# A change to a kernel

A Trainium2 kernel in raw Bass. Each change is traced through the code before it is run; then its result is given, and at the end why.

## The inputs

From the reference program:

~~~python
D_MODEL = 1024
BATCH = 1
SEQ = 128
DEPTH = 2
DEC_BATCH = 1
DEC_SEQ = 256
PAST_LEN = 128
GRID_W = 64
HEAD_DIM = 64
ROPE_BASE = 10000.0
QBLOCK = 128
A_HEADS = 8
A_KV_HEADS = 2
WINDOW = 128
B_HEADS = 8
B_DK = 64
B_DV = 64
RET_CHUNK = 128
C_HEADS = 16
NB_ROWS = 8
NB_COLS = 16
D_FF = 2816
N_EXPERTS = 8
TOP_K = 2
D_FF_EXPERT = 2816
N_EVEN = (DEPTH + 1) // 2
N_ODD = DEPTH // 2
EPS = 1e-6
NEG = -1e30
A_Q = A_HEADS * HEAD_DIM
A_KV = A_KV_HEADS * HEAD_DIM
B_QK = B_HEADS * B_DK
B_V = B_HEADS * B_DV
IN_EVEN = A_Q + 2 * A_KV + 2 * B_QK + 2 * B_V
MIX_EVEN = A_Q + B_V
C_W = C_HEADS * HEAD_DIM
kernel_name = 'hybrid_diffusion_prefix_step'
_drawn_inputs = setup_inputs
def setup_inputs(seed: int = 0) -> dict:
    key = jax.random.key(seed)
    ks = jax.random.split(key, 32)
    def nrm(i, shape, scale):
        return jax.random.normal(ks[i], shape, jnp.float32) * scale
    D = D_MODEL
    base = jnp.asarray(np.log(2.0 ** (5 + np.arange(B_HEADS)) - 1.0), jnp.float32)
    return {
        'x_prompt': nrm(0, (BATCH, SEQ, D), 1.0),
        'x_sample': nrm(1, (DEC_BATCH, DEC_SEQ, D), 1.0),
        'cache_a_k': nrm(2, (DEC_BATCH, N_EVEN, PAST_LEN, A_KV_HEADS, HEAD_DIM), 1.0),
        'cache_a_v': nrm(3, (DEC_BATCH, N_EVEN, PAST_LEN, A_KV_HEADS, HEAD_DIM), 1.0),
        'state_ret_fwd': nrm(4, (DEC_BATCH, N_EVEN, B_HEADS, B_DK, B_DV), 1.0),
        'state_ret_bwd': nrm(5, (DEC_BATCH, N_EVEN, B_HEADS, B_DK, B_DV), 1.0),
        'cache_c_k': nrm(6, (DEC_BATCH, N_ODD, PAST_LEN, C_HEADS, HEAD_DIM), 1.0),
        'cache_c_v': nrm(7, (DEC_BATCH, N_ODD, PAST_LEN, C_HEADS, HEAD_DIM), 1.0),
        'c': nrm(8, (DEC_BATCH, D), 1.0),
        'c_ctx': nrm(9, (D,), 1.0),
        'mod_w': nrm(10, (DEPTH, D, 6 * D), D ** -0.5),
        'mod_b': nrm(11, (DEPTH, 6 * D), 0.02),
        'norm1_g': 1.0 + nrm(12, (DEPTH, D), 0.02),
        'norm2_g': 1.0 + nrm(13, (DEPTH, D), 0.02),
        'final_g': 1.0 + nrm(14, (D,), 0.02),
        'ev_w_in': nrm(15, (N_EVEN, D, IN_EVEN), D ** -0.5),
        'ev_w_out': nrm(16, (N_EVEN, MIX_EVEN, D), MIX_EVEN ** -0.5),
        'ev_sink': nrm(17, (N_EVEN, A_HEADS), 0.5),
        'ev_ret_logit_fwd': base + nrm(18, (N_EVEN, B_HEADS), 0.1),
        'ev_ret_logit_bwd': base + nrm(19, (N_EVEN, B_HEADS), 0.1),
        'ev_ffn_w_gu': nrm(20, (N_EVEN, D, 2 * D_FF), D ** -0.5),
        'ev_ffn_w_down': nrm(21, (N_EVEN, D_FF, D), D_FF ** -0.5),
        'od_w_qkv': nrm(22, (N_ODD, D, 3 * C_W), D ** -0.5),
        'od_w_out': nrm(23, (N_ODD, C_W, D), C_W ** -0.5),
        'od_rpb': nrm(24, (N_ODD, C_HEADS, 2 * NB_ROWS - 1, 2 * NB_COLS - 1), 0.1),
        'od_w_router': nrm(25, (N_ODD, D, N_EXPERTS), D ** -0.5),
        'od_moe_w_gu': nrm(26, (N_ODD, N_EXPERTS, D, 2 * D_FF_EXPERT), D ** -0.5),
        'od_moe_w_down': nrm(27, (N_ODD, N_EXPERTS, D_FF_EXPERT, D), D_FF_EXPERT ** -0.5),
    }
def setup_inputs(seed=0):
    import zlib
    import numpy as np
    out = dict(_drawn_inputs(seed))
    spreads = {}
    factors = {'final_g': 7.888, 'ev_sink': 8.0, 'od_rpb': 3.055}
    for name, (base, spread) in spreads.items():
        noise = np.random.default_rng([zlib.crc32(name.encode()), seed]).standard_normal(out[name].shape)
        drawn = base * np.exp(spread * noise) if base else spread * noise
        out[name] = jnp.asarray(drawn.astype(out[name].dtype))
    for name, factor in factors.items():
        out[name] = (out[name] * factor).astype(out[name].dtype)
    return out
~~~

## The kernel

This version passes the check below. Parts that the changes do not touch are left out, as marked.

~~~python
from contextlib import ExitStack
import numpy as np
import concourse.bass as bass
from concourse import mybir
F32 = mybir.dt.float32
F32R = mybir.dt.float32r
I32 = mybir.dt.int32
U32 = mybir.dt.uint32
ALU = mybir.AluOpType
ACT = mybir.ActivationFunctionType
AX = mybir.AxisListType.X
P = 128
D = 1024
KD = D // P
T = 3
# ... lines 16 to 25 left out
FF = 2816
E = 8
# ... lines 28 to 34 left out
FS = 512
NS = -(-FF // FS)
FF_PH = []
# ... lines 38 to 42 left out
GB = FF_PH[-1][2] + FF_PH[-1][3]
DB = FF // P
EB = GB + DB
RM = 11
# ... lines 47 to 53 stand in the diff
MOD_EARLY, MOD_PER = 2, 2
IN_BLOCKS = IN_EVEN * KD // BLK
# ... lines 56 to 70 left out
CONSTS = {}
# ... lines 72 to 77 left out
NCONST = _at
def constants():
    c = np.zeros((P, NCONST), np.float32)
    def put(name, a):
        o, n = CONSTS[name]
        c[:, o:o + n] = np.asarray(a, np.float64).reshape(P, n)
    i = np.arange(P)
    put("ident", np.eye(P))
    put("ones", np.ones((P, P)))
# ... lines 87 to 93 stand in the diff
            sel[:, r, m] = 1
    put("sel", sel.reshape(P, 4 * P))
    nf = DH // 4
    inv = 10000.0 ** (-np.arange(nf, dtype=np.float32) / np.float32(nf))
# ... lines 98 to 111 left out
    put("decay_at", np.tile(np.concatenate([i + 1, P - i]), (P, 1)))
# ... lines 113 to 119 left out
def build(nc, a, outs):
    (x_prompt, x_sample, cache_a_k, cache_a_v, st_f, st_b, cache_c_k, cache_c_v, c_in, c_ctx, mod_w, mod_b,
     norm1_g, norm2_g, final_g, w_in, w_out0, sink, lg_f, lg_b, w_gu, w_down, w_qkv, w_out1, rpb, w_router,
# ... lines 123 to 129 stand in the diff
            return ctx.enter_context(nc.semaphore(name))
        top = [0]
        def sb(name, shape, dt=F32, at=None):
            n = 4 * int(np.prod(shape[1:]))
            n = (n + 31) // 32 * 32
            o = top[0] if at is None else at
            h = nc.alloc_sbuf_tensor_at(name, shape, dt, offset=o)
            if at is None:
                top[0] = o + n
            return h
        first = ctx.enter_context(nc.sbuf_tensor("first", [P, 16], F32))
# ... lines 141 to 147 left out
        hT_hi = sb("hT_hi", [P, KD, T * P], F32R)
        eT_lo = sb("eT_lo", [P, KD, P], F32R, at=top[0])
        hT_lo = sb("hT_lo", [P, KD, T * P], F32R)
        mrow = sb("mrow", [P, D])
# ... lines 152 to 159 stand in the diff
        region = top[0]
        top[0] = region
        h = sb("h", [P, T, D])
        act_at = top[0]
        acc = sb("acc", [P, T, D])
# ... lines 165 to 171 left out
        oF = sb("oF", [P, DB, OV])
# ... lines 173 to 183 stand in the diff
        moe_top = top[0] + 4 * BLK
        top[0] = act_at + 12 * 1024
        wr = sb("wr", [P, KD, E])
        wr_hi = sb("wr_hi", [P, KD, E], F32R)
# ... lines 188 to 192 left out
        m1 = sb("m1", [P, T, E])
        m2 = sb("m2", [P, T, E])
        msk = sb("msk", [P, T, E])
        rt = sb("rt", [P, 8, T])
        om = sb("om", [P, 2, T, E])
        ow = sb("ow", [P, T, E])
        orf = sb("orf", [P, 2, T])
# ... lines 200 to 224 left out
        more = sb("more", [P, NCONST - CONSTS["ropec"][0]])
# ... lines 226 to 238 left out
        up = sb("up", [P, 2, 4, DH])
# ... lines 240 to 261 left out
        ps = ctx.enter_context(nc.psum_tensor("ps", [P, 8, 512], F32))
# ... lines 263 to 266 left out
        ident = cst("ident")
# ... lines 268 to 296 left out
        gate_ps = sem("gate_ps")
        gate_ev = sem("gate_ev")
        tin_ps = sem("tin_ps")
# ... lines 300 to 351 left out
        ft_ps = sem("ft_ps")
# ... lines 353 to 360 stand in the diff
        e_fhi = sem("e_fhi")
        e_flo = sem("e_flo")
        go_ps = sem("go_ps")
# ... lines 364 to 378 stand in the diff
        x_sg = sem("x_sg")
        x_gu = sem("x_gu")
# ... lines 381 to 390 stand in the diff
        rt_v = sem("rt_v")
# ... lines 392 to 406 stand in the diff
        def slot_r(b):
            return b % RAW
        def conv_hi(act, b, n=None, loads=None):
# ... lines 410 to 412 left out
            nc.scalar.activation(whi[:, r, :], rawb[:, s, :], ACT.Copy).then_inc(hi_done, 1)
# ... lines 414 to 478 left out
        TURN[GB + 3] = NS - 1
        def turned_at(b, nt):
            return [(TURN[b], t) for t in range(min(nt, 2)) if b in TURN] + \
# ... lines 482 to 491 stand in the diff
        block = ctx.enter_context(nc.Block())
# ... lines 493 to 551 left out
        def _(pool):
# ... lines 553 to 622 left out
            for d, dst in enumerate((new_f, new_b)):
                for u in range(2):
# ... lines 625 to 630 stand in the diff
            oc = CONSTS["cmask"][0]
# ... lines 632 to 647 left out
            for i in range(8):
# ... lines 649 to 655 left out
                nc.gpsimd.tensor_tensor(v, bmr[:, i % 2, :, :, ::-1], m, ALU.add).then_inc(bm_ok, 1)
            pool.dma_start(new_c_k[0, 0].rearrange("t h d -> t (h d)"), proj1[:, 0, C_W:2 * C_W]).then_inc(stored, 16)
            pool.dma_start(new_c_v[0, 0].rearrange("t h d -> t (h d)"), proj1[:, 0, 2 * C_W:]).then_inc(stored, 16)
            norm_rows(3)
# ... lines 660 to 681 stand in the diff
                pool.dma_start(dst, h[:, t, :]).then_inc(stored, 16)
            pool.wait_ge(stored, 16 * 11)
        @block.tensor
        def _(pe):
# ... lines 686 to 950 left out
            def gather(half):
                for c in range(4):
                    k = 4 * half + c
                    for m in range(T):
                        mm = nc.tensor.matmul(ps[:, 6 + half, c * P:(c + 1) * P], h[:, m, k * P:(k + 1) * P],
                                              oh[:, m, 0:P], start=(m == 0), stop=(m == T - 1))
                return mm
            def gather_over():
                for k in range(KD):
                    for m in range(T):
# ... lines 961 to 991 stand in the diff
                    if more:
                        if s:
                            pe.wait_ge(e_fhi, e * NS + s)
# ... lines 995 to 1011 stand in the diff
                for s, g, j0, nb, o, n in FF_PH:
                    rows = BLK // n
                    for i in range(nb):
                        b = j0 + i
                        begin(b)
                        for kk in range(rows):
                            k = i * rows + kk
                            if k == 0 and s:
                                pe.wait_ge(e_gu if g else e_sg, e * NS + s)
                            mm = mm3(ps[:, g, 0:n], eT_hi[:, k, :], eT_lo[:, k, :], moe_cols(whi, b, n)[:, kk, :],
                                     moe_cols(wlo, b, n)[:, kk, :], k == 0, k == KD - 1)
                        if more:
# ... lines 1024 to 1026 left out
                            if g and s and not i:
                                pe.wait_ge(e_fhi, e * NS + s)
                            for kk in range(rows):
                                k = i * rows + kk
                                for q in range(GROUPS[n]):
                                    c = kk * n + q * P
                                    mm = nc.tensor.matmul(ps[q * OV:(q + 1) * OV, 2 + g, 0:P], oT[:, k, :],
                                                          moe_raw(b)[:, c:c + P], start=(k == 0), stop=(k == KD - 1))
                        mm.then_inc(pe_used, 1)
                for j in range(DB):
                    b = GB + j
# ... lines 1038 to 1043 stand in the diff
                    for half in range(2):
                        mm = mm3(ps[:, 4 + half, :], eF_hi[:, j, :], eF_lo[:, j, :], w_hi[:, half, :], w_lo[:, half, :],
                                 j == 0, j == DB - 1)
                    if more:
                        for q in range(4):
                            mm = nc.tensor.matmul(ps[q * OV:(q + 1) * OV, 2, 0:2 * P], oF[:, j, :],
                                                  moe_raw(b)[:, q * 2 * P:(q + 1) * 2 * P], start=(j == 0),
                                                  stop=(j == DB - 1))
                    mm.then_inc(pe_used, 1)
# ... lines 1053 to 1067 stand in the diff
                        b = j0 + i
                        pe.wait_ge(x_lo, at(EB, b + 1 + RAW))
# ... lines 1070 to 1074 left out
                        mm.then_inc(x_pe, 1)
                    if g:
                        pe.wait_ge(x_gu, at(NS, s + 1))
                        for c in range(n // P):
                            mm = nc.tensor.transpose(ps[:, 6, c * P:(c + 1) * P], eg[:, c * P:(c + 1) * P], ident)
                        mm.then_inc(x_ft, 1)
                        pe.wait_ge(x_flo, at(NS, s + 1))
                for j in range(DB):
                    b = GB + j
                    pe.wait_ge(x_lo, at(EB, b + 1 + RAW))
                    for half in range(2):
                        c = slice(512 * half, 512 * (half + 1))
# ... lines 1087 to 1097 stand in the diff
            pe.wait_ge(cs_lo, 1)
# ... lines 1099 to 1147 left out
                    mm = nc.tensor.matmul(ps[:, 3 + t, 0:E], cst("before") if m == t else cst("ones"), msk[:, m, :],
                                          start=(m == 0), stop=(m == t))
# ... lines 1150 to 1152 left out
            pe.wait_ge(routed, 1)
            pe.wait_ge(oh_v, 1)
            for half in range(2):
                gather(half).then_inc(ga_ps, 1)
            for e in range(E):
                n_tok = pe.value_load(counts[0:1, e:e + 1], min_val=0, max_val=T * P)
                with pe.If(n_tok < P + 1):
# ... lines 1160 to 1178 stand in the diff
                            extra(e, p)
                    pe.nop()
        @block.scalar
        def _(act):
# ... lines 1183 to 1329 left out
            def gathered(half, n):
                act.wait_ge(ga_ps, n)
                nc.scalar.activation(eT_hi[:, 4 * half:4 * half + 4, :],
                                     ps[:, 6 + half, :].rearrange("p (k n) -> p k n", n=P), ACT.Copy).then_inc(ga_hi, 1)
            def take_over(e):
                act.wait_ge(pe_used, B_MOE + HL + e * EB)
                if e > 1:
                    act.wait_ge(yo_out, 64 * (e - 1))
# ... lines 1338 to 1344 stand in the diff
                        moe_hi(act, ahead_moe[0])
# ... lines 1346 to 1348 left out
                act.wait_ge(go_ps, e + 1)
                nc.scalar.activation(oT[:, :, :], ps[:, 3, 2 * P:4 * P].rearrange("p (k n) -> p k n", n=OV), ACT.Copy)\
                    .then_inc(go_ev, 1)
                for b in range(EB):
                    conv(e * EB + b + HL)
                    if b in TURN:
                        s, n = TURN[b], WIDTH[TURN[b]]
                        act.wait_ge(e_ft, e * NS + s + 1)
                        nc.scalar.activation(oF[:, 4 * s:4 * s + n // P, :],
                                             ps[:, 3, P:P + GROUPS[n] * OV].rearrange("p (c m) -> p c m", m=OV), ACT.Copy)
                        nc.scalar.activation(eF_hi[:, 4 * s:4 * s + n // P, :],
                                             ps[:, 6 + s % 2, 0:n].rearrange("p (c m) -> p c m", m=P),
                                             ACT.Copy).then_inc(e_fhi, 1)
                    if b in G_END:
                        s, n = G_END[b], WIDTH[G_END[b]]
# ... lines 1364 to 1375 stand in the diff
                def at(n, v):
                    return e * (XT * n) + p * n + v
                gu = kn(moe_gu[0, bass.ds(e, 1)].rearrange("e d n -> (e d) n"))
# ... lines 1379 to 1381 left out
                def load(b):
                    act.wait_ge(x_lo, at(EB, b + 1))
# ... lines 1384 to 1391 left out
                for half in range(2):
# ... lines 1393 to 1400 stand in the diff
                    nc.scalar.activation(whi[:, b % HL, :], rawb[:, b % RAW, :], ACT.Copy).then_inc(x_hi, 1)
                    if b + RAW < EB:
                        load(b + RAW)
                for s, g, j0, nb, o, n in FF_PH:
                    for b in range(j0, j0 + nb):
                        conv(b)
                    act.wait_ge(x_pe, at(EB, j0 + nb + HL))
                    if not g:
                        nc.scalar.activation(eg[:, 0:n], ps[:, 0, 0:n], ACT.Silu).then_inc(x_sg, 1)
                    else:
                        act.wait_ge(x_ft, at(NS, s + 1))
                        nc.scalar.activation(eF_hi[:, 4 * s:4 * s + n // P, :],
                                             ps[:, 6, 0:n].rearrange("p (c m) -> p c m", m=P), ACT.Copy).then_inc(x_fhi, 1)
# ... lines 1414 to 1420 stand in the diff
            act.wait_ge(cs_zero, 1)
            nc.scalar.activation(cs_by_k[:, :, 0:2], ccol[:, :].rearrange("p (a k) -> p k a", a=2), ACT.Copy).then_inc(cs_hi, 1)
# ... lines 1423 to 1459 left out
            nc.scalar.activation(wr_hi[:, :, :], wr[:, :, :], ACT.Copy).then_inc(wr_v, 1)
            act.wait_ge(rt_v, 1)
            nc.scalar.activation(rt[:, 1, :], rt[:, 0, :], ACT.Exp).then_inc(rt_a, 1)
# ... lines 1463 to 1467 left out
            act.wait_ge(routed, 1)
            for half in range(2):
# ... lines 1470 to 1487 stand in the diff
                                act.sem_inc(s, 16 * EB // RAW)
                    with act.Else():
# ... lines 1490 to 1495 stand in the diff
            chain = Chain(dve, dch)
            def scale_rows(n):
                dve.wait_ge(g_in, 16 * (n + 1))
                dve.wait_ge(m_in, 96 * (n + 1))
                nc.vector.tensor_tensor(mrow[96:102, :], mrow[32:38, :], gbc[32:38, :], ALU.mult).then_inc(mg_v, 1)
            def split_rows(n):
                dve.wait_ge(mr_h, n + 1)
                nc.vector.tensor_tensor(mr_lo[:, :], mrow[:, :], mr_hi[:, :].bitcast(F32), ALU.subtract).then_inc(mr_l, 1)
            def norm_rows(n):
                dve.wait_ge(nsq, T * (n + 1))
                nc.vector.tensor_scalar(st[:, 3:6], st[:, 0:3], 1.0 / D, EPS, ALU.mult, ALU.add).then_inc(nms, 1)
# ... lines 1507 to 1741 left out
            def one_hot(e):
                for m in range(T):
                    ins = nc.vector.tensor_scalar(oh[:, m, :], cst("slots"), posm[:, m, e:e + 1], None, ALU.is_equal)
                ins.then_inc(oh_v, 1)
            def gathered(half, n):
                dve.wait_ge(ga_hi, n)
# ... lines 1748 to 1763 stand in the diff
                        moe_lo(dve, ahead_moe[0])
                        ahead_moe[0] += 1
                for b in range(EB):
                    conv(e * EB + b + HL)
                    if b in TURN:
                        s, n = TURN[b], WIDTH[TURN[b]]
                        dve.wait_ge(e_fhi, e * NS + s + 1)
                        nc.vector.tensor_tensor(eF_lo[:, 4 * s:4 * s + n // P, :],
                                                ps[:, 6 + s % 2, 0:n].rearrange("p (c m) -> p c m", m=P),
                                                eF_hi[:, 4 * s:4 * s + n // P, :].bitcast(F32), ALU.subtract).then_inc(e_flo, 1)
                    if b in U_END:
                        s, n = U_END[b], WIDTH[U_END[b]]
                        dve.wait_ge(pe_used, B_MOE + e * EB + b + HL)
# ... lines 1777 to 1790 stand in the diff
                def at(n, v):
                    return e * (XT * n) + p * n + v
                dve.wait_ge(x_xp, e * (1 + XT) + p + 1)
                for m in range(T):
                    ins = nc.vector.tensor_scalar(oh[:, m, 0:P], cst("slots")[:, 0:P], xpos[:, m:m + 1], None, ALU.is_equal)
                ins.then_inc(x_oh, 1)
                dve.wait_ge(x_oh, at(1, 1))
                nc.vector.tensor_scalar(xpos[:, :], xpos[:, :], -1.0 * P, None, ALU.add).then_inc(x_xp, 1)
                def conv(b):
                    dve.wait_ge(x_hi, at(EB, b + 1))
                    nc.vector.tensor_tensor(wlo[:, b % HL, :], rawb[:, b % RAW, :], whi[:, b % HL, :].bitcast(F32),
                                            ALU.subtract).then_inc(x_lo, 1)
                for half in range(2):
                    dve.wait_ge(x_ghi, at(2, half + 1))
                    sl = (slice(None), slice(4 * half, 4 * half + 4), slice(None))
                    nc.vector.tensor_tensor(eT_lo[sl], ps[:, 6 + half, :].rearrange("p (k n) -> p k n", n=P),
                                            eT_hi[sl].bitcast(F32), ALU.subtract).then_inc(x_glo, 1)
                for s, g, j0, nb, o, n in FF_PH:
                    for b in range(j0, j0 + nb):
                        conv(b)
                    if g:
                        dve.wait_ge(x_pe, at(EB, j0 + nb + HL))
                        dve.wait_ge(x_sg, at(NS, s + 1))
                        nc.vector.tensor_tensor(eg[:, 0:n], eg[:, 0:n], ps[:, 1, 0:n], ALU.mult).then_inc(x_gu, 1)
                        dve.wait_ge(x_fhi, at(NS, s + 1))
                        nc.vector.tensor_tensor(eF_lo[:, 4 * s:4 * s + n // P, :],
                                                ps[:, 6, 0:n].rearrange("p (c m) -> p c m", m=P),
# ... lines 1818 to 1833 stand in the diff
                for t in range(T):
# ... lines 1835 to 1839 left out
                nc.vector.tensor_tensor(rt[:, 0, :], best[:, :, 1], best[:, :, 0], ALU.subtract).then_inc(rt_v, 1)
# ... lines 1841 to 1843 left out
                nc.vector.tensor_tensor(msk[:, :, :], m1[:, :, :], m2[:, :, :], ALU.add).then_inc(rt_v, 1)
                dve.wait_ge(rt_a, 1)
                chain(nc.vector.tensor_scalar(rt[:, 2, :], rt[:, 1, :], 1.0, None, ALU.add))
                chain(nc.vector.reciprocal(rt[:, 3, :], rt[:, 2, :]))
# ... lines 1848 to 1891 stand in the diff
            nc.vector.memset(cs4[:, :].bitcast(F32), 0.0).then_inc(cs_zero, 1)
            dve.wait_ge(cs_hi, 1)
            nc.vector.tensor_tensor(cs_by_k[:, :, 2:4], ccol[:, :].rearrange("p (a k) -> p k a", a=2),
                                    cs_by_k[:, :, 0:2].bitcast(F32), ALU.subtract).then_inc(cs_lo, 1)
# ... lines 1896 to 1916 left out
# ... lines 1917 to 1922 stand in the diff
                    add_to_x(t, slice(512 * half, 512 * (half + 1)), ps[:, 2 * t + half, :])
# ... lines 1924 to 1929 left out
# ... lines 1930 to 1936 stand in the diff
            while ahead_moe[0] < HL:
                moe_lo(dve, ahead_moe[0])
# ... lines 1939 to 1959 stand in the diff
                        nc.vector.tensor_scalar(xpos[:, :], posm[:, :, bass.ds(e, 1)].rearrange("p t o -> p (t o)"), -1.0 * CAP,
                                                None, ALU.add).then_inc(x_xp, 1)
                        with dve.Fori(0, XT) as p:
# ... lines 1963 to 1974 stand in the diff
# ... lines 1975 to 1990 left out
        args.append(nc.dram_tensor(name, a.shape, mybir.dt.from_np(a.dtype), kind="ExternalInput").ap())
# ... lines 1992 to 1995 left out
~~~

## The check

Each version is built for the chip and then run in the instruction-level simulator with its race detector on. The run must end, and the outputs must be finite and agree with the reference within bounds. A version can fail by a data race, a semaphore race, a deadlock, NaN or inf, wrong values, a read of memory that it has not written, or a refusal by the build. The simulator fills memory that was never written with NaN and refuses most reads of bytes that still belong to an earlier tile.

## Change 1, to the kernel above

~~~diff
--- before.py
+++ after.py
@@ -47,7 +47,7 @@
 OV = 32
 CAP = P + OV
 XT = 2
-FAR = 1 << 20
+PITCH = CAP + XT * P
 MOD_CH, MOD_STEP = 12, 3
 B_MOD0 = 0
 B_MOD1 = B_MOD0 + MOD_CH * SB
@@ -87,7 +87,7 @@
     put("before", i[:, None] < i[None, :])
     put("slots", np.tile(np.arange(CAP), (P, 1)))
     put("experts", np.tile(np.arange(E), (P, 1)))
-    put("orow", np.tile(np.arange(E) * OV - P - FAR, (P, 1)))
+    put("orow", np.tile(np.arange(E) * PITCH, (P, 1)))
     sel = np.zeros((4, 32, 4, P))
     for m, rows in enumerate(((0, 2, 4), (1, 3, 4), (0, 2, 4, 5), (1, 3, 4, 5))):
         for r in rows:
@@ -123,7 +123,8 @@
      moe_gu, moe_down, const) = a
     y_prompt, y_sample, new_a_k, new_a_v, new_f, new_b, new_c_k, new_c_v = outs
     mods = nc.dram_tensor("mods_scratch", [4, 2 * MOD_CH * 512], F32).ap()
-    over = nc.dram_tensor("over_scratch", [E * OV, D], F32).ap()
+    rows_in = nc.dram_tensor("rows_in_scratch", [E * PITCH, D], F32).ap()
+    rows_out = nc.dram_tensor("rows_out_scratch", [E * PITCH, D], F32).ap()
     padded = nc.dram_tensor("rpb_scratch", [C_HEADS * DR, PADW], F32).ap()
     with ExitStack() as ctx:
         def sem(name):
@@ -152,8 +153,7 @@
         gate = sb("gate", [P, 2, D])
         gbc = sb("gbc", [P, D])
         st = sb("st", [P, 64])
-        comb = sb("comb", [P, T, 1 + E])
-        posm = sb("posm", [P, T, E + 1])
+        posm = sb("posm", [P, T, E])
         counts = sb("counts", [1, E + 1], I32)
         gk = sb("gk", [P, 2, T])
         orow = sb("orow", [P, 2, T], U32)
@@ -173,11 +173,11 @@
         oT = sb("oT", [P, KD, OV])
         eg = sb("eg", [P, FS])
         og = sb("og", [P, P])
-        y_hi_t = sb("y_hi_t", [P, D], F32R)
-        y_lo_t = sb("y_lo_t", [P, D], F32R)
+        yr = sb("yr", [P, D])
+        xr = sb("xr", [P, D])
+        xro = sb("xro", [OV, D])
         yo = sb("yo", [P, 2 * P])
         oh = sb("oh", [P, T, CAP])
-        ohT = sb("ohT", [P, T * P], F32R)
         xpos = sb("xpos", [P, T])
         oy = sb("oy", [P, 2, T, D], at=top[0])
         rawx = sb("rawx", [P, RM - RAW, BLK])
@@ -353,8 +353,13 @@
         ft_hi = sem("ft_hi")
         ft_lo = sem("ft_lo")
         m_ld = [sem(f"m_ld{i}") for i in range(RM)]
-        y_hi = sem("y_hi")
-        y_lo = sem("y_lo")
+        zeroed = sem("zeroed")
+        zero_out = sem("zero_out")
+        disp = sem("disp")
+        xr_in = sem("xr_in")
+        xro_in = sem("xro_in")
+        y_ev = sem("y_ev")
+        yr_out = sem("yr_out")
         e_sg = sem("e_sg")
         e_gu = sem("e_gu")
         e_ft = sem("e_ft")
@@ -364,15 +369,14 @@
         go_ev = sem("go_ev")
         yo_ev = sem("yo_ev")
         yo_out = sem("yo_out")
-        oy_in = sem("oy_in")
+        oy_in = [sem(f"oy_in{t}") for t in range(T)]
         x_oh = sem("x_oh")
-        x_go = sem("x_go")
+        x_go_pe = sem("x_go_pe")
+        x_go_act = sem("x_go_act")
         x_xp = sem("x_xp")
         x_ga = sem("x_ga")
         x_ghi = sem("x_ghi")
         x_glo = sem("x_glo")
-        x_ot = sem("x_ot")
-        x_otv = sem("x_otv")
         x_hi = sem("x_hi")
         x_lo = sem("x_lo")
         x_pe = sem("x_pe")
@@ -381,10 +385,9 @@
         x_ft = sem("x_ft")
         x_fhi = sem("x_fhi")
         x_flo = sem("x_flo")
-        x_yhi = sem("x_yhi")
-        x_ylo = sem("x_ylo")
-        x_sc = sem("x_sc")
-        x_scv = sem("x_scv")
+        x_y = sem("x_y")
+        x_out = sem("x_out")
+        x_done = sem("x_done")
         wr_in = sem("wr_in")
         wr_v = sem("wr_v")
         lo_ps = sem("lo_ps")
@@ -392,15 +395,10 @@
         rt_a = sem("rt_a")
         pos_ps = sem("pos_ps")
         routed = sem("routed")
-        acc_z = sem("acc_z")
         oh_v = sem("oh_v")
         ga_ps = sem("ga_ps")
         ga_hi = sem("ga_hi")
         ga_lo = sem("ga_lo")
-        oht_ps = sem("oht_ps")
-        oht_ev = sem("oht_ev")
-        sc_ps = sem("sc_ps")
-        sc_v = sem("sc_v")
         stored = sem("stored")
         def slot_h(b):
             return b % HL
@@ -482,10 +480,7 @@
                    [(TURN[b - 1], 2) for _ in range(nt - 2) if b - 1 in TURN]
         WIDTH = {ph[0]: ph[5] for ph in FF_PH}
         Y_LAST = 1
-        SCATTER = {b: i for i, b in enumerate((4, 6, 8, 13, 15, 17))}
-        OH_TURN = GB + 5
-        ONE_HOT = GB + 10
-        GATHER = {GB + 12: 0, GB + 14: 1}
+        GATHER = {GB + 8: 0, GB + 10: 1}
         GROUPS = {n: min(4, n // P) for n in WIDTH.values()}
         GN_ROOT = 12
         GM_DONE = [0, T * len(IN_CH)]
@@ -625,6 +620,15 @@
                     pool.dma_start(dst[0, 0].rearrange("(i u) k v -> u k i v", u=2)[u],
                                    up[DH * u:DH * (u + 1), d, :, :]).then_inc(stored, 16)
             norm_rows(2)
+            pool.wait_ge(tin_ps, 18)
+            nc.gpsimd.memset(h[:, 0, :], 0.0).then_inc(zeroed, 1)
+            pool.wait_ge(zeroed, 1)
+            for e in range(E):
+                pool.dma_start(rows_in[e * PITCH:e * PITCH + P, :], h[:, 0, :]).then_inc(zero_out, 16)
+                pool.dma_start(rows_in[e * PITCH + P:e * PITCH + CAP, :], h[0:OV, 0, :]).then_inc(zero_out, 16)
+                for p in range(XT):
+                    o = e * PITCH + CAP + p * P
+                    pool.dma_start(rows_out[o:o + P, :], h[:, 0, :]).then_inc(zero_out, 16)
             pool.wait_ge(x_upd, 12)
             pool.dma_start(ck1[:, :], cache_c_k[0, 0].rearrange("t h d -> t (h d)")).then_inc(c1_in, 16)
             pool.dma_start(cv1[:, :], cache_c_v[0, 0].rearrange("t h d -> t (h d)")).then_inc(c1_in, 16)
@@ -660,22 +664,40 @@
             pool.wait_ge(stored, 16 * 8)
             pool.wait_ge(x_upd, 18)
             pool.dma_start(wr[:, :, :], kn(w_router[0]), allow_slow_non_contiguous=True).then_inc(wr_in, 16)
-            pool.wait_ge(gate_ps, 4)
-            nc.gpsimd.memset(acc[:, :, :], 0.0).then_inc(acc_z, 1)
             pool.wait_ge(h_rows, 12)
             pool.dma_start(gbc[:, :], final_g.partition_broadcast(P)).then_inc(g_in, 16)
-            for e in range(E):
-                pool.wait_ge(yo_ev, e + 2)
-                for g in range(4):
-                    pool.dma_start(over[e * OV:(e + 1) * OV, g * 2 * P:(g + 1) * 2 * P],
-                                   yo[g * OV:(g + 1) * OV, :]).then_inc(yo_out, 16)
-            pool.wait_ge(yo_out, 64 * E)
             pool.wait_ge(routed, 2)
             for c in range(2):
                 for t in range(T):
-                    pool.indirect_dma_start(oy[:, c, t, :], None, over,
-                                            bass.IndirectOffsetOnAxis(ap=orow[:, c, t:t + 1], axis=0),
-                                            bounds_check=E * OV - 1, oob_is_err=False).then_inc(oy_in, 16)
+                    pool.indirect_dma_start(rows_in, bass.IndirectOffsetOnAxis(ap=orow[:, c, t:t + 1], axis=0),
+                                            h[:, t, :], None).then_inc(disp, 16)
+            pool.wait_ge(disp, 16 * 2 * T)
+            pool.dma_start(xr[:, :], rows_in[PITCH:PITCH + P, :]).then_inc(xr_in, 16)
+            for e in range(E):
+                if e + 1 < E:
+                    pool.wait_ge(go_ps, e + 1)
+                    if e:
+                        pool.wait_ge(xro_in, 16 * e)
+                    o = (e + 1) * PITCH
+                    pool.dma_start(xro[:, :], rows_in[o + P:o + CAP, :]).then_inc(xro_in, 16)
+                if e + 2 < E:
+                    pool.wait_ge(ga_ps, 2 * (e + 2))
+                    o = (e + 2) * PITCH
+                    pool.dma_start(xr[:, :], rows_in[o:o + P, :]).then_inc(xr_in, 16)
+                o = e * PITCH
+                pool.wait_ge(y_ev, e + 1)
+                pool.dma_start(rows_out[o:o + P, :], yr[:, :]).then_inc(yr_out, 16)
+                pool.wait_ge(yo_ev, e + 2)
+                for g in range(4):
+                    pool.dma_start(rows_out[o + P:o + CAP, g * 2 * P:(g + 1) * 2 * P],
+                                   yo[g * OV:(g + 1) * OV, :]).then_inc(yo_out, 16)
+            pool.wait_ge(yr_out, 16 * E)
+            pool.wait_ge(yo_out, 64 * E)
+            pool.wait_ge(x_done, 1)
+            for t in range(T):
+                for c in range(2):
+                    pool.indirect_dma_start(oy[:, c, t, :], None, rows_out,
+                                            bass.IndirectOffsetOnAxis(ap=orow[:, c, t:t + 1], axis=0)).then_inc(oy_in[t], 16)
             for t in range(T):
                 pool.wait_ge(h_rows, 13 + t)
                 dst = y_prompt[0] if t == 0 else y_sample[0, (t - 1) * P:t * P, :]
@@ -961,31 +983,29 @@
                         mm = nc.tensor.matmul(ps[:, 3, 2 * P + k * OV:2 * P + (k + 1) * OV], h[:, m, k * P:(k + 1) * P],
                                               oh[:, m, P:CAP], start=(m == 0), stop=(m == T - 1))
                 return mm
-            def scatter(m, half):
-                o = ps[:, 6 + half, :]
-                yc = slice(512 * half, 512 * (half + 1))
-                nc.tensor.matmul(o, ohT[:, m * P:(m + 1) * P], y_hi_t[:, yc], start=True, stop=False)
-                return nc.tensor.matmul(o, ohT[:, m * P:(m + 1) * P], y_lo_t[:, yc], start=False, stop=True)
-            def scatter_last(e, i, within=True):
-                if i == 0:
-                    pe.wait_ge(y_lo, e + 1)
-                if i == 4 and within:
-                    pe.wait_ge(e_flo, e * NS + 1)
-                if i > 1 or not within:
-                    pe.wait_ge(sc_v, e * 6 + max(i - 1, 0))
-                scatter(i // 2, i % 2).then_inc(sc_ps, 1)
+            def turn_rows(half):
+                for c in range(4):
+                    mm = nc.tensor.transpose(ps[:, 6 + half, c * P:(c + 1) * P],
+                                             xr[:, (4 * half + c) * P:(4 * half + c + 1) * P], ident)
+                return mm
+            def turn_over():
+                for k in range(KD):
+                    mm = nc.tensor.transpose(ps[:, 3, 2 * P + k * OV:2 * P + (k + 1) * OV], xro[:, k * P:(k + 1) * P],
+                                             ident[0:OV, 0:OV])
+                return mm
             def expert(e, more):
-                if more:
-                    pe.wait_ge(oh_v, e + 1)
+                if more and e == 0:
+                    pe.wait_ge(oh_v, 1)
                     gather_over().then_inc(go_ps, 1)
+                elif more:
+                    pe.wait_ge(xro_in, 16 * e)
+                    turn_over().then_inc(go_ps, 1)
                 else:
                     pe.sem_inc(go_ps, 1)
                 pe.wait_ge(ga_lo, e * 2 + 2)
                 def turn(s):
                     pe.wait_ge(e_gu, e * NS + (s + 1))
-                    if s < 2:
-                        pe.wait_ge(sc_v, e * 6 + 3 * (s + 1))
-                    else:
+                    if s >= 2:
                         pe.wait_ge(e_flo, e * NS + (s - 1))
                     for c in range(WIDTH[s] // P):
                         mm = nc.tensor.transpose(ps[:, 6 + s % 2, c * P:(c + 1) * P], eg[:, c * P:(c + 1) * P], ident)
@@ -995,17 +1015,10 @@
                         mm = nc.tensor.transpose(ps[:, 3, P:2 * P], og[:, :], ident)
                     mm.then_inc(e_ft, 1)
                 def begin(b):
-                    if b in SCATTER:
-                        scatter_last(e, SCATTER[b])
-                    if b == OH_TURN:
+                    if b in GATHER and e + 1 < E:
                         pe.wait_ge(e_flo, e * NS + NS)
-                        for m in range(T):
-                            mm = nc.tensor.transpose(ps[:, 6, m * P:(m + 1) * P], oh[:, m, 0:P], ident)
-                        mm.then_inc(oht_ps, 1)
-                    if b in GATHER:
-                        pe.wait_ge(oht_ev, e + 1)
-                        pe.wait_ge(oh_v, e + 2)
-                        gather(GATHER[b]).then_inc(ga_ps, 1)
+                        pe.wait_ge(xr_in, 16 * (e + 1))
+                        turn_rows(GATHER[b]).then_inc(ga_ps, 1)
                     if b in TURN:
                         turn(TURN[b])
                     pe.wait_ge(lo_done, e * EB + (B_MOE + b + 1 + RAW))
@@ -1038,6 +1051,8 @@
                     begin(b)
                     if j == 0:
                         pe.wait_ge(e_sg, e * NS + NS)
+                        if e:
+                            pe.wait_ge(y_ev, e)
                     if j % 4 == 0:
                         pe.wait_ge(e_flo, e * NS + (j // 4 + 1))
                     w_hi, w_lo = (moe_cols(w, b, 512) for w in (whi, wlo))
@@ -1053,15 +1068,11 @@
             def extra(e, p):
                 def at(n, v):
                     return e * (XT * n) + p * n + v
-                pe.wait_ge(x_scv, at(6, 1))
+                pe.wait_ge(x_y, at(1, 1))
                 pe.wait_ge(x_oh, at(1, 1))
                 for half in range(2):
                     gather(half).then_inc(x_ga, 1)
-                for m in range(T):
-                    mm = nc.tensor.transpose(ps[:, 0, m * P:(m + 1) * P], oh[:, m, 0:P], ident)
-                mm.then_inc(x_ot, 1)
                 pe.wait_ge(x_glo, at(2, 2))
-                pe.wait_ge(x_otv, at(1, 1))
                 for s, g, j0, nb, o, n in FF_PH:
                     rows = BLK // n
                     for i in range(nb):
@@ -1087,11 +1098,6 @@
                         mm = mm3(ps[:, 4 + half, :], eF_hi[:, j, :], eF_lo[:, j, :], whi[:, b % HL, c], wlo[:, b % HL, c],
                                  j == 0, j == DB - 1)
                     mm.then_inc(x_pe, 1)
-                pe.wait_ge(x_ylo, at(1, 1))
-                for i in range(6):
-                    if i > 1:
-                        pe.wait_ge(x_scv, at(6, i))
-                    scatter(i // 2, i % 2).then_inc(x_sc, 1)
             pe.wait_ge(crow_in, 32)
             pe.wait_ge(keep_in, 16)
             nc.tensor.transpose(ps[:, 6, 0:16], crow[:, :], ident[0:16, 0:16]).then_inc(cc_t, 1)
@@ -1160,19 +1166,17 @@
                     expert(e, False)
                 with pe.Else():
                     expert(e, True)
-            for i in range(6):
-                scatter_last(E, i, within=False)
-            pe.wait_ge(sc_v, E * 6 + 6)
+            pe.wait_ge(y_ev, E)
             most = pe.value_load(counts[0:1, E:E + 1], min_val=0, max_val=T * P)
             with pe.If(most < CAP + 1):
                 pe.nop()
             with pe.Else():
                 with pe.Fori(0, E) as e:
-                    pe.wait_ge(x_scv, e * (6 * XT) + 1)
-                    pe.sem_inc(x_go, 1)
+                    pe.wait_ge(x_y, e * XT + 1)
+                    pe.sem_inc(x_go_pe, 1)
                     n_tok = pe.value_load(counts[0:1, bass.ds(e, 1)], min_val=0, max_val=T * P)
                     with pe.If(n_tok < CAP + 1):
-                        for s, n in ((x_ga, 2), (x_ot, 1), (x_pe, EB), (x_ft, NS), (x_sc, 6)):
+                        for s, n in ((x_ga, 2), (x_pe, EB), (x_ft, NS)):
                             pe.sem_inc(s, XT * n)
                     with pe.Else():
                         with pe.Fori(0, XT) as p:
@@ -1338,7 +1342,9 @@
                 nc.scalar.activation(yo[:, :], ps[:, 2, 0:2 * P], ACT.Copy).then_inc(yo_ev, 1)
             def take_y(e):
                 act.wait_ge(pe_used, B_MOE + HL + e * EB)
-                nc.scalar.activation(y_hi_t[:, :], ps[:, 4:6, :].rearrange("p a n -> p (a n)"), ACT.Copy).then_inc(y_hi, 1)
+                if e > 1:
+                    act.wait_ge(yr_out, 16 * (e - 1))
+                nc.scalar.activation(yr[:, :], ps[:, 4:6, :].rearrange("p a n -> p (a n)"), ACT.Copy).then_inc(y_ev, 1)
             def expert(e):
                 def conv(end):
                     while ahead_moe[0] < min(end, E * EB):
@@ -1364,12 +1370,9 @@
                         act.wait_ge(pe_used, B_MOE + e * EB + b + 1 + HL)
                         nc.scalar.activation(eg[:, 0:n], ps[:, 0, 0:n], ACT.Silu)
                         nc.scalar.activation(og[:, :], ps[:, 2, 0:P], ACT.Silu).then_inc(e_sg, 1)
-                    if b == Y_LAST:
+                    if b == Y_LAST and e:
                         take_y(e)
-                    if b == OH_TURN:
-                        act.wait_ge(oht_ps, e + 1)
-                        nc.scalar.activation(ohT[:, :], ps[:, 6, 0:T * P], ACT.Copy).then_inc(oht_ev, 1)
-                    if b in GATHER:
+                    if b in GATHER and e + 1 < E:
                         gathered(GATHER[b], e * 2 + 3 + GATHER[b])
                 conv((e + 1) * EB + HL)
             def extra(e, p):
@@ -1393,8 +1396,6 @@
                     act.wait_ge(x_ga, at(2, half + 1))
                     nc.scalar.activation(eT_hi[:, 4 * half:4 * half + 4, :],
                                          ps[:, 6 + half, :].rearrange("p (k n) -> p k n", n=P), ACT.Copy).then_inc(x_ghi, 1)
-                act.wait_ge(x_ot, at(1, 1))
-                nc.scalar.activation(ohT[:, :], ps[:, 0, 0:T * P], ACT.Copy).then_inc(x_otv, 1)
                 def conv(b):
                     act.wait_ge(w_loaded[b % RAW], at(16 * EB // RAW, BEFORE[b % RAW] + 16 * (b // RAW + 1)))
                     act.wait_ge(x_pe, at(EB, b + 1))
@@ -1414,7 +1415,10 @@
                 for b in range(GB, EB):
                     conv(b)
                 act.wait_ge(x_pe, at(EB, EB + HL))
-                nc.scalar.activation(y_hi_t[:, :], ps[:, 4:6, :].rearrange("p a n -> p (a n)"), ACT.Copy).then_inc(x_yhi, 1)
+                nc.scalar.activation(yr[:, :], ps[:, 4:6, :].rearrange("p a n -> p (a n)"), ACT.Copy).then_inc(x_y, 1)
+                act.wait_ge(x_y, at(1, 2))
+                act.dma_start(rows_out[bass.ds(e * PITCH + (p * P + CAP), P), :], yr[:, :]).then_inc(x_out, 16)
+                act.wait_ge(x_out, at(16, 16))
             act.wait_ge(cc_t, 1)
             nc.scalar.activation(ccol[:, :], ps[:, 6, 0:16], ACT.Silu).then_inc(cc_silu, 1)
             act.wait_ge(cc_silu, 1)
@@ -1470,18 +1474,19 @@
                 gathered(half, half + 1)
             for e in range(E):
                 expert(e)
+            take_y(E)
             take_over(E)
-            take_y(E)
             most = act.value_load(counts[0:1, E:E + 1], min_val=0, max_val=T * P)
             with act.If(most < CAP + 1):
                 act.nop()
             with act.Else():
+                act.wait_ge(yr_out, 16 * E)
                 with act.Fori(0, E) as e:
-                    act.wait_ge(x_scv, e * (6 * XT) + 1)
-                    act.sem_inc(x_go, 1)
+                    act.wait_ge(x_y, e * XT + 1)
+                    act.sem_inc(x_go_act, 1)
                     n_tok = act.value_load(counts[0:1, bass.ds(e, 1)], min_val=0, max_val=T * P)
                     with act.If(n_tok < CAP + 1):
-                        for s, n in ((x_ghi, 2), (x_otv, 1), (x_hi, EB), (x_sg, NS), (x_fhi, NS), (x_yhi, 1)):
+                        for s, n in ((x_ghi, 2), (x_hi, EB), (x_sg, NS), (x_fhi, NS), (x_y, 1), (x_out, 16)):
                             act.sem_inc(s, XT * n)
                         for s in w_loaded:
                             for p in range(XT):
@@ -1490,6 +1495,7 @@
                         with act.Fori(0, XT) as p:
                             extra(e, p)
                     act.nop()
+            act.sem_inc(x_done, 1)
             norm_stats(4)
         @block.vector
         def _(dve):
@@ -1748,16 +1754,6 @@
                 sl = (slice(None), slice(4 * half, 4 * half + 4), slice(None))
                 nc.vector.tensor_tensor(eT_lo[sl], ps[:, 6 + half, :].rearrange("p (k n) -> p k n", n=P),
                                         eT_hi[sl].bitcast(F32), ALU.subtract).then_inc(ga_lo, 1)
-            def scattered(e, i):
-                dve.wait_ge(sc_ps, e * 6 + (i + 1))
-                m, half = i // 2, i % 2
-                cols = slice(512 * half, 512 * (half + 1))
-                nc.vector.scalar_tensor_tensor(out=acc[:, m, cols], in0=ps[:, 6 + half, :], scalar=comb[:, m, e:e + 1],
-                                               in1=acc[:, m, cols], op0=ALU.mult, op1=ALU.add).then_inc(sc_v, 1)
-            def split_y(e):
-                dve.wait_ge(y_hi, e + 1)
-                nc.vector.tensor_tensor(y_lo_t[:, :], ps[:, 4:6, :].rearrange("p a n -> p (a n)"),
-                                        y_hi_t[:, :].bitcast(F32), ALU.subtract).then_inc(y_lo, 1)
             def expert(e):
                 def conv(end):
                     while ahead_moe[0] < min(end, E * EB):
@@ -1777,14 +1773,7 @@
                         dve.wait_ge(e_sg, e * NS + s + 1)
                         nc.vector.tensor_tensor(eg[:, 0:n], eg[:, 0:n], ps[:, 1, 0:n], ALU.mult)
                         nc.vector.tensor_tensor(og[:, :], og[:, :], ps[:, 3, 0:P], ALU.mult).then_inc(e_gu, 1)
-                    if b == Y_LAST:
-                        split_y(e)
-                    if b in SCATTER:
-                        scattered(e, SCATTER[b])
-                    if b == ONE_HOT:
-                        dve.wait_ge(oht_ev, e + 1)
-                        one_hot(e + 1)
-                    if b in GATHER:
+                    if b in GATHER and e + 1 < E:
                         gathered(GATHER[b], e * 2 + 3 + GATHER[b])
                 conv((e + 1) * EB + HL)
             def extra(e, p):
@@ -1818,16 +1807,6 @@
                                                 eF_hi[:, 4 * s:4 * s + n // P, :].bitcast(F32), ALU.subtract).then_inc(x_flo, 1)
                 for b in range(GB, EB):
                     conv(b)
-                dve.wait_ge(x_yhi, at(1, 1))
-                nc.vector.tensor_tensor(y_lo_t[:, :], ps[:, 4:6, :].rearrange("p a n -> p (a n)"),
-                                        y_hi_t[:, :].bitcast(F32), ALU.subtract).then_inc(x_ylo, 1)
-                for i in range(6):
-                    m, half = i // 2, i % 2
-                    cols = slice(512 * half, 512 * (half + 1))
-                    dve.wait_ge(x_sc, at(6, i + 1))
-                    nc.vector.scalar_tensor_tensor(out=acc[:, m, cols], in0=ps[:, 6 + half, :],
-                                                   scalar=comb[:, m, bass.ds(e + 1, 1)], in1=acc[:, m, cols],
-                                                   op0=ALU.mult, op1=ALU.add).then_inc(x_scv, 1)
             def route():
                 dve.wait_ge(wr_v, 1)
                 nc.vector.tensor_tensor(wr_lo[:, :, :], wr[:, :, :], wr_hi[:, :, :].bitcast(F32), ALU.subtract).then_inc(wr_v, 1)
@@ -1848,44 +1827,30 @@
                 chain(nc.vector.tensor_tensor(rt[:, 4, :], rt[:, 1, :], rt[:, 3, :], ALU.mult))
                 chain(nc.vector.tensor_copy(om[:, 0, :, :], m1[:, :, :]))
                 chain(nc.vector.tensor_copy(om[:, 1, :, :], m2[:, :, :]))
-                for t in range(T):
-                    chain(nc.vector.tensor_scalar(m1[:, t, :], m1[:, t, :], rt[:, 3, t:t + 1], None, ALU.mult))
-                    chain(nc.vector.scalar_tensor_tensor(out=comb[:, t, 1:], in0=m2[:, t, :], scalar=rt[:, 4, t:t + 1],
-                                                         in1=m1[:, t, :], op0=ALU.mult, op1=ALU.add))
+                chain(nc.vector.tensor_copy(gk[:, :, :], rt[:, 3:5, :]))
                 dve.wait_ge(pos_ps, 1)
                 dve.wait_ge(rt_v, 2)
                 for t in range(T):
                     chain(nc.vector.scalar_tensor_tensor(out=posm[:, t, 0:E], in0=ps[:, 3 + t, 0:E], scalar=1.0,
                                                          in1=msk[:, t, :], op0=ALU.add, op1=ALU.mult))
                 chain(nc.vector.tensor_scalar(posm[:, :, :], posm[:, :, :], -1.0, None, ALU.add))
-                nc.vector.memset(comb[:, :, 0:1], 0.0)
-                dve.wait_ge(acc_z, 1)
                 chain(nc.vector.tensor_copy(counts[:, 0:E], ps[0:1, 6, 0:E]))
                 chain(nc.vector.tensor_reduce(counts[:, E:E + 1], ps[0:1, 6, 0:E], AX, ALU.max))
-                chain(nc.vector.memset(ohT[:, :].bitcast(F32), 0.0))
                 nc.vector.memset(first[:, 1:2], 0.0).then_inc(routed, 1)
-            def over_rows():
-                pos = posm[:, :, 0:E]
+            def row_addresses():
                 orow_of = cst("orow").unsqueeze(1).to_broadcast([P, T, E])
-                chain(nc.vector.tensor_scalar(ow[:, :, :], pos, P - 0.5, None, ALU.is_gt))
-                chain(nc.vector.scalar_tensor_tensor(out=ow[:, :, :], in0=pos, scalar=CAP - 0.5, in1=ow[:, :, :],
-                                                     op0=ALU.is_lt, op1=ALU.mult))
+                chain(nc.vector.tensor_tensor(ow[:, :, :], posm[:, :, :], orow_of, ALU.add))
                 for c in range(2):
                     chain(nc.vector.tensor_tensor(om[:, c, :, :], om[:, c, :, :], ow[:, :, :], ALU.mult))
                     chain(nc.vector.tensor_reduce(orf[:, c, :], om[:, c, :, :], AX, ALU.add))
-                    chain(nc.vector.tensor_tensor(gk[:, c, :], rt[:, 3 + c, :], orf[:, c, :], ALU.mult))
-                chain(nc.vector.tensor_tensor(ow[:, :, :], pos, orow_of, ALU.add))
-                for c in range(2):
-                    chain(nc.vector.tensor_tensor(om[:, c, :, :], om[:, c, :, :], ow[:, :, :], ALU.mult))
-                    chain(nc.vector.tensor_reduce(orf[:, c, :], om[:, c, :, :], AX, ALU.add))
-                nc.vector.tensor_scalar(orow[:, :, :], orf[:, :, :], 1.0 * FAR, None, ALU.add).then_inc(routed, 1)
+                nc.vector.tensor_copy(orow[:, :, :], orf[:, :, :]).then_inc(routed, 1)
             nc.vector.memset(mrow[:, :], 0.0).then_inc(mr_z, 1)
             nc.vector.memset(first[:, 0:1], 0.0).then_inc(lo_done, RAW)
             nc.vector.memset(first[:, 1:2], 0.0).then_inc(pe_used, HL)
             nc.vector.memset(first[:, 2:3], 0.0).then_inc(mst_free, 1)
             nc.vector.memset(first[:, 4:5], 0.0).then_inc(yo_ev, 1)
             nc.vector.memset(first[:, 6:7], 0.0).then_inc(x_lo, RAW)
-            nc.vector.memset(first[:, 8:9], 0.0).then_inc(x_scv, 1)
+            nc.vector.memset(first[:, 8:9], 0.0).then_inc(x_y, 1)
             nc.vector.memset(first[:, 7:8], 0.0).then_inc(x_pe, HL)
             nc.vector.memset(first[:, 3:4], 0.0).then_inc(mod_ev, MOD_STEP)
             chain(nc.vector.memset(first[:, 5:6], 1.0))
@@ -1917,6 +1882,7 @@
             split_rows(2)
             ahead.to(B_QKV + HL - 1)
             dve.wait_ge(gate_ev, 2)
+            dve.wait_ge(zero_out, 16 * (2 + XT) * E)
             for t in range(T):
                 for half in range(2):
                     dve.wait_ge(pe_used, B_FFN + EB + HL)
@@ -1930,7 +1896,6 @@
             split_rows(3)
             dense(OUT_CH[1], n=2)
             norm(3, 5)
-            nc.vector.memset(posm[:, :, E:], 0.0)
             route()
             one_hot(0)
             ahead_moe = [0]
@@ -1939,21 +1904,19 @@
                 ahead_moe[0] += 1
             for half in range(2):
                 gathered(half, half + 1)
-            over_rows()
+            row_addresses()
             for e in range(E):
                 expert(e)
-            split_y(E)
-            for i in range(6):
-                scattered(E, i)
             most = dve.value_load(counts[0:1, E:E + 1], min_val=0, max_val=T * P)
             with dve.If(most < CAP + 1):
                 dve.nop()
             with dve.Else():
                 with dve.Fori(0, E) as e:
-                    dve.wait_ge(x_go, e * 2 + 2)
+                    dve.wait_ge(x_go_pe, e + 1)
+                    dve.wait_ge(x_go_act, e + 1)
                     n_tok = dve.value_load(counts[0:1, bass.ds(e, 1)], min_val=0, max_val=T * P)
                     with dve.If(n_tok < CAP + 1):
-                        for s, n in ((x_oh, 1), (x_xp, 1), (x_glo, 2), (x_lo, EB), (x_gu, NS), (x_flo, NS), (x_ylo, 1), (x_scv, 6)):
+                        for s, n in ((x_oh, 1), (x_xp, 1), (x_glo, 2), (x_lo, EB), (x_gu, NS), (x_flo, NS)):
                             dve.sem_inc(s, XT * n)
                         dve.sem_inc(x_xp, 1)
                     with dve.Else():
@@ -1963,12 +1926,11 @@
                             extra(e, p)
                     dve.nop()
             dve.wait_ge(gate_ev, 4)
-            dve.wait_ge(sc_v, E * 6 + 6)
-            dve.wait_ge(oy_in, 16 * 6)
             for t in range(T):
-                for c in range(2):
-                    chain(nc.vector.scalar_tensor_tensor(out=acc[:, t, :], in0=oy[:, c, t, :], scalar=gk[:, c, t:t + 1],
-                                                         in1=acc[:, t, :], op0=ALU.mult, op1=ALU.add))
+                dve.wait_ge(oy_in[t], 32)
+                chain(nc.vector.tensor_scalar(acc[:, t, :], oy[:, 0, t, :], gk[:, 0, t:t + 1], None, ALU.mult))
+                chain(nc.vector.scalar_tensor_tensor(out=acc[:, t, :], in0=oy[:, 1, t, :], scalar=gk[:, 1, t:t + 1],
+                                                     in1=acc[:, t, :], op0=ALU.mult, op1=ALU.add))
                 chain(nc.vector.tensor_tensor(acc[:, t, :], acc[:, t, :], gate[:, min(t, 1), :], ALU.mult))
                 nc.vector.tensor_tensor(x[:, t, :], x[:, t, :], acc[:, t, :], ALU.add).then_inc(x_upd, 1)
             norm_rows(4)
~~~

### Trace

1. Hunks in order.
- Constants: `FAR` leaves; `PITCH = 160 + 256 = 416`; `orow` becomes e*416.
- DRAM: `over` leaves; `rows_in`, `rows_out` enter, 3328 rows each.
- SBUF: `comb`, `y_hi_t`, `y_lo_t`, `ohT` leave; `yr`, `xr`, `xro` enter; `posm` loses a column.
- Semaphores: the scatter and one-hot-turn ones leave; `zeroed`, `zero_out`, `disp`, `xr_in`, `xro_in`, `y_ev`, `yr_out`, `x_y`, `x_out`, `x_done` and two `x_go` enter; `oy_in` becomes a list of three.
- Schedule: `GATHER` moves to GB+8 and GB+10.
- Pool: zeroes through `h[:, 0, :]`, dispatches rows, loads `xr`/`xro`, stores `yr`/`yo`, gathers `oy`.
- PE: `turn_rows` (banks 6, 7), `turn_over` (bank 3), new waits on `y_ev` and `x_y`.
- ACT: `take_y` into `yr`; the extra pass stores by DMA.
- DVE: scatter accumulation leaves; row addresses, a `zero_out` wait and a two-term combine enter.

2. Addresses. `posm` is the position for a selected expert. Positions reach at most 383, below 416, so the largest row is 7*416+383 = 3295: in bounds and exact in fp32. `om` holds the one-hot choices copied from `m1` and `m2`, so the multiply and add-reduce leave one address. `rt[:, 3:5, :]` is [P,2,T], the shape of `gk`, and both weights are chained before the copy. The former extra column of `posm` has no remaining reader: `one_hot` is called only with 0, and the extra pass uses columns 0 to 7.

3. Does zeroing deadlock? Pool waits `tin_ps` 18 before the memset, and DVE waits `zero_out` 16*4*8 = 512 before the update of x behind `pe_used, B_FFN + EB + HL`. If 18 needed the norm after that update, the two would block each other. The increments of `tin_ps` are left out. The printed call `norm(3, 5)` suggests that the fourth norm is turn round 5. Rounds 0 to 5 would then be norm, mixer output, norm, for each layer, and six half-row turns per round put 18 at the end of round 2, the FFN input. On that reading the memset follows the last reader of `h` and DVE's wait precedes the next writer. This is an inference, not a printed proof.

4. Zero coverage. Per expert there are two `rows_in` DMAs (128+32 rows) and two `rows_out` DMAs (256 rows), four in all, matching `2 + XT`. Pool does not wait for them before dispatch. However, DVE waits for all 512 and later raises `routed` to 2, which Pool awaits. Zero write before scatter is closed transitively, for `rows_out` too.

5. Dispatch. Six indirect DMAs write `rows_in`. The Trainium skill's DMA page requires unique indices within one scatter; positions within an expert are distinct, so each DMA's 128 rows are. The two choices of one token name different experts, so the six are disjoint as well. `disp` is awaited at its full 96 before any read. Whether the detector judges such writes by actual rows is not printed.

6. `xr` by hand. One load before the loop serves expert 1 (`xr_in` 16). During expert 0, PE waits 16 and turns, taking `ga_ps` from 2 to 4. Pool at e=0 waits `2*(0+2)=4`, then loads expert 2, so 32 is reached for expert 1's wait. At e=5 it waits 14 and loads expert 7; at e=6 and 7 no load is made. PE skips the turn at e=7, and so do ACT and DVE. The `ga_lo` need at e=7 is 16, made of 2 plus seven pairs.

7. `xro`. At e=0 Pool waits `go_ps` 1 and loads expert 1. PE at e=1 waits 16 and raises `go_ps` to 2; Pool at e=1 awaits 2 and `xro_in` 16 before overwriting. In the `more=False` branch `sem_inc(go_ps)` is a sequencer increment, but no `xro` read belongs to that expert and earlier turns are covered by their own `go_ps` increments, which Pool has awaited. Operand shapes agree: [32,128] with a 32x32 identity gives [128,32].

8. `yr`. `take_y(1)` in expert 1 takes expert 0's banks 4 and 5, giving `y_ev` 1; Pool at e=0 awaits 1 and stores. `take_y(2)` waits `yr_out` 16. The last, `take_y(8)`, waits 112. PE at the first down block of e waits `y_ev` e, so banks 4 and 5 are not overwritten early. Can Pool be stuck? At e=0 it needs `y_ev` 1 and `yo_ev` 2, both early in expert 1. PE's needs up to there, `xro_in` 16 and `xr_in` 16, are already issued. Expert 1's later `xr_in` 32 was also issued before those waits. No cycle.

9. Banks 6 and 7 without `sc_v`. Turns 0 and 1 follow `ga_lo e*2+2`, which covers the last ACT and DVE readers. Turns 2 and up wait `e_flo`. `turn_rows` waits `e_flo` NS. GB+8 comes after the last turn at GB+3, so PE awaits work whose inputs exist. Writing `eT` at GB+8 comes after the gate and up blocks of the same expert, all earlier in PE order.

10. The extra pass. `x_y` starts at 1; each pass adds one, a skip adds two. PE waits `e*2+p+1`, ACT waits one more before its DMA and then the full `x_out`, so `yr` is free for the next pass. ACT can now skip ahead of DVE, since its own increments satisfy its wait. A real expert still holds it on `x_ga`, `x_pe` and `x_lo`, which PE and DVE own, and these counts are monotone. DVE's writes to `oh` wait for `x_go_pe`. ACT's first new write of `yr` waits `yr_out` 128.

11. Final gather. `oy` lies over `rawx`. Pool waits `yo_out` 512, which follows `take_over(E)` and the final `pe_used`, hence the last raw reads, and `x_done` after any extra stores. ACT's `sem_inc` is not a datapath completion signal, but the stores were separately awaited by `x_out`. Every address gathered was written: below 128 by `yr`, below 160 by `yo`, above by zeroing or the extra pass. `oy_in[t]` is awaited at its full 32. `acc` is first written by `tensor_scalar` and then read through `chain`, so the missing memset does no harm.

12. Space. Added: 3*4096 = 12288 bytes. Removed: 8192 + 1536 + 128 for `comb`, and 32 from `posm`. Growth is 2400 bytes per partition; the total cannot be formed from the printed lines.

13. Weighing. No fault follows from the printed lines. The remaining doubts are the `tin_ps` count, space, and the detector's view of the scatters. The riskiest new access is the Pool memset of `h[:, 0, :]`, guarded by `pool.wait_ge(tin_ps, 18)` before and `dve.wait_ge(zero_out, 16 * (2 + XT) * E)` after. The forecast is a pass.

Verdict before the run: it passes the check (chance of passing: 76 in 100).

### Result

The version passed the check. It also gave the right result on a Trainium2 chip.

## Why change 1 passed

A near version failed with a data race:

~~~text
RaceCondition: Single-core race (core 0)
WRITE(xro_79) without proper synchronization with prior op WRITE(xro_79) that updates xro_in to 32, but this WRITE only waited on xro_in >= 16. Both are SDMA packets (numbered per (queue, engine) ring, over the whole run, in the order their producers registered them): prior is packets on SWDGE queue 0 (qPoolDynamic) engines 0,1,2,3,4,5,6,7,8,9,10,11,12,13,14,15 (#175 on engine 0); current is packets on SWDGE queue 0 (qPoolDynamic) engines 0,1,2,3,4,5,6,7,8,9,10,11,12,13,14,15 (#182 on engine 0): same ring (engine 0), but no packet from #175 up to (not including) #182 carries DMB or WB, and a b [cut]
[cut]
~~~

From that version to this one (the hunks that bear on the fault; 6 others are left out):

~~~diff
--- before.py
+++ after.py
@@ -673,4 +677,6 @@
                 if e + 1 < E:
                     pool.wait_ge(go_ps, e + 1)
+                    if e:
+                        pool.wait_ge(xro_in, 16 * e)
                     o = (e + 1) * PITCH
                     pool.dma_start(xro[:, :], rows_in[o + P:o + CAP, :]).then_inc(xro_in, 16)
~~~

The place that broke in the near version is the single buffer `xro`. Pool reloads it after `pool.wait_ge(go_ps, e + 1)`. When an expert after the first takes `expert(e, True)`, PE first does `pe.wait_ge(xro_in, 16 * e)`, so `go_ps` also shows that the load landed. An expert with `n_tok < P + 1` only does `pe.sem_inc(go_ps, 1)` and waits for no load. The next load of `xro` can then be issued while the former one is still writing.

The passing version closes this with `if e: pool.wait_ge(xro_in, 16 * e)`. The near version lacks it. Its message names two writes of `xro`, the prior raising `xro_in` to 32, the current ordered only after 16. That fits Pool's load at e=1 and the next at e=2, with expert 2 likely taking the short branch. At e=2 the added line waits for 32.

The message gives the rule: two writes of the same bytes by packets on one SWDGE ring without a barrier are not ordered. The DMA page agrees: for two writes like these, the same queue is no substitute for a wait on the full completion count. The other differing hunks are left out as not bearing on the fault; what each alone prevents is not run.

The trace in hindsight. The forecast was right. Step 7 decided it in part: it quotes the short branch and states that Pool awaits `xro_in` 16 before overwriting. It then argues only about reads ("no `xro` read belongs to that expert") and misses that this branch leaves the two loads unordered, write against write, without Pool's own wait. Step 13 ranks the memset of `h` as riskiest; the near run broke at `xro`.

Recounted: 3295, 512, 14, 112, 128 and 2400 hold.

Step 3 rests on left-out `tin_ps` increments and is a guess. The result settles that count, the space and the detector's view of the scatters for this version and these inputs.

To carry over. When one buffer is reloaded by DMA behind a consumer's semaphore, check every branch that raises that semaphore: if one raises it without waiting for the load, give the issuing queue its own wait on the former load's full completion count, or let that branch wait for it first.
